# A change to a kernel

A Trainium2 kernel in raw Bass. Each change is traced through the code before it is run; then its result is given, and at the end why.

## The inputs

From the reference program:

~~~python
D_MODEL = 1024
BATCH = 1
SEQ = 512
DEPTH = 2
DEC_BATCH = 8
DEC_SEQ = 1
PAST_LEN = 2048
PAGE_SIZE = 128
N_A_LAYERS = DEPTH // 2
N_B_LAYERS = DEPTH - N_A_LAYERS
SSM_GROUP = 16
SSM_GROUPS = D_MODEL // SSM_GROUP
SSM_STATE = 64
DT_MIN = 0.001
DT_MAX = 0.1
N_HEADS = 16
QK_NOPE = 64
QK_ROPE = 32
V_HEAD = 64
Q_LORA = 512
KV_LORA = 256
ROPE_THETA = 10000.0
Q_BLOCK = 128
SM_SCALE = 1.0 / math.sqrt(QK_NOPE + QK_ROPE)
NEG_INF = -1e30
PEER_HEADS = 8
N_KEYS = 128
N_EXPERTS = N_KEYS * N_KEYS
PEER_D_KEY = 256
PEER_TOPK = 16
PEER_TOKEN_BLOCK = 128
EPS = 1e-6
kernel_name = "yoco_s5_mla_peer_adaln_step"
~~~

The reference program's inputs, by name, type and shape:

~~~text
x_prompt: float32 [1, 512, 1024]
x_sample: float32 [8, 1, 1024]
state_ssm_re: float32 [1, 8, 64, 64]
state_ssm_im: float32 [1, 8, 64, 64]
cache_kv_latent: float32 [160, 128, 256]
cache_k_rope: float32 [160, 128, 32]
page_table: int32 [8, 16]
c_prompt: float32 [1, 1024]
c_sample: float32 [8, 1024]
w_mod: float32 [2, 1024, 6144]
b_mod: float32 [2, 6144]
g_norm: float32 [2, 2, 1024]
ssm_a_re: float32 [1, 64, 64]
ssm_a_im: float32 [1, 64, 64]
ssm_log_dt: float32 [1, 64]
ssm_b_re: float32 [1, 64, 64, 16]
ssm_b_im: float32 [1, 64, 64, 16]
ssm_c_re: float32 [1, 64, 16, 64]
ssm_c_im: float32 [1, 64, 16, 64]
ssm_d: float32 [1, 1024]
ssm_w_glu: float32 [1, 1024, 2048]
w_mod_kv: float32 [1024, 2048]
b_mod_kv: float32 [2048]
g_kv_norm: float32 [1024]
w_dkv: float32 [1024, 256]
g_ckv: float32 [256]
w_kr: float32 [1024, 32]
w_ukv: float32 [256, 16, 128]
w_dq: float32 [1, 1024, 512]
g_cq: float32 [1, 512]
w_uq: float32 [1, 512, 1536]
w_o: float32 [1, 1024, 1024]
peer_w_q: float32 [2, 1024, 2048]
peer_keys: float32 [2, 8, 2, 128, 128]
peer_u: float32 [2, 16384, 1024]
peer_v: float32 [2, 16384, 1024]
w_mod_final: float32 [1024, 2048]
b_mod_final: float32 [2048]
g_final: float32 [1024]
~~~

## The kernel

This version passes the check below. Parts that the changes do not touch are left out, as marked.

~~~python
from contextlib import ExitStack
import numpy as np
import concourse.bass as bass
from concourse import mybir
F32 = mybir.dt.float32
I32 = mybir.dt.int32
U32 = mybir.dt.uint32
ALU = mybir.AluOpType
ACT = mybir.ActivationFunctionType
AX = mybir.AxisListType
P = 128
D = 1024
# ... lines 13 to 15 left out
NB = 8
NC9 = 1 + NB
EPS = 1e-6
G = 64
GP = 16
N = 64
TC = 8
CH = SEQ // TC
UC = CH + 2 * NB
# ... lines 25 to 27 left out
TOPK = 16
HQ = PH * 2 * P
N_EXP = N_KEYS * N_KEYS
RING = 6
# ... lines 32 to 47 left out
def program(nc, a):
    with ExitStack() as ctx:
# ... lines 50 to 55 left out
        psum = ctx.enter_context(nc.psum_tensor("psum", [P, 8, 512], F32))
        def at(off, n, p0=0, p1=P):
            assert off + n <= ARENA, (off, n)
            return arena[p0:p1, off:off + n]
# ... lines 60 to 66 left out
        x3s_dram = scratch("xs_after_attention", (NB, D))
        x2_dram = scratch("x_after_layer0", (SEQ, D))
        x2s_dram = scratch("xs_after_layer0", (NB, D))
        o = 0
# ... lines 71 to 76 stand in the diff
        MODB = o; o += 2 * MB
        LAMT = o; o += 8 * (G // 2)
        ST0 = o; o += 2 * (G // 2) * NB
# ... lines 80 to 85 left out
        BL = o; o += G * P
# ... lines 87 to 104 left out
        ident = at(IDENT, P)
# ... lines 106 to 144 left out
        s_in = sem("inputs_loaded")
# ... lines 146 to 198 left out
        def row_no(passes, stage, j):
            slot = row_slot(stage, j)
            before = sum(row_slot(q, m) == slot for q in passes[:passes.index(stage)] for m in range(5))
            return 16 * (before + sum(row_slot(stage, m) == slot for m in range(j + 1)))
# ... lines 203 to 217 left out
        def pairs(eng, first, last, pair):
# ... lines 219 to 221 left out
            with eng.Fori(first // 2 + (first == 0), last // 2) as i:
# ... lines 223 to 236 left out
        RINGP = o; o += RING * 2 * D
        XT = o; o += 2 * D
        HT = o; o += 2 * D
# ... lines 240 to 242 left out
        PMOD = o; o += 6 * D
# ... lines 244 to 246 left out
        CAND = o; o += 256
        ONEH = CAND; o += 256
        BV = o; o += PH * TOPK
# ... lines 250 to 256 stand in the diff
        IDXP = DOTS + 4 * P
        assert IDXP + 2 * P <= R32_END
        FMOD = o; o += 2 * D
        FG = o; o += D
        HSP = o; o += D
# ... lines 262 to 277 stand in the diff
        s_pw = sem("peer_weights_loaded")
        s_pmod = sem("peer_mods_loaded")
        s_pmr = sem("peer_mods_ready")
# ... lines 281 to 286 left out
        s_psc = sem("key_scores_copied")
# ... lines 288 to 293 left out
        landed = [sem(f"expert_row_landed{r}") for r in range(RING)]
        freed = [sem(f"expert_row_used{r}") for r in range(RING)]
        s_dg = sem("weight_diagonals_ready")
        s_yp = sem("peer_sum_closed")
        s_yr = sem("peer_sum_read")
# ... lines 299 to 304 left out
        def slots_of(t):
            return P if t % 5 < 4 else SGRP
# ... lines 307 to 309 left out
        def peer_plan(layer):
            t0 = 5 * layer
            plan = []
            def prep(t, extra, m0):
                for m, what in enumerate(("squares", "means", "roots", "norm", "shifted")):
                    extra[m0 + m].append((what, t))
                extra[m0 + 7].append(("turn", t, 0))
                extra[m0 + 8].append(("turn", t, 1))
                extra[m0 + 9].append(("turned", t))
                for m in range(4):
                    for q in range(4):
                        extra[m0 + 11 + 5 * m + q].append(("query", t, m, q))
                    extra[m0 + 16 + 5 * m].append(("queried", t, m))
                    extra[m0 + 18 + 5 * m].append(("score", t, m))
                    extra[m0 + 20 + 5 * m].append(("scored", t, m))
            first = [[] for _ in range(64)]
            prep(t0, first, 0)
            for steps in first[:21]:
                plan += steps
            plan += [("top", t0, 0, part) for part in range(6)]
            plan += [("shift", t0, 0, 1), ("exps", t0, 0, 1), ("gates", t0, 0, 1)]
            for b in range(5):
                t = t0 + b
                extra = [[] for _ in range(slots_of(t))]
                if b == 0:
                    for m, steps in enumerate(first[21:36]):
                        extra[m // 3] += steps
                    for h in range(1, PH):
                        for part in range(6):
                            extra[6 * h + part - 5].append(("top", t0, h, part))
                        extra[6 * h].append(("shift", t0, h, h + 1))
# ... lines 341 to 352 stand in the diff
                    at_ += 22
                    gap = 1.3 if b == 0 else 1.5 if b == 3 else 1.75
                    for m in range(6 * PH):
                        extra[at_ + int(gap * m)].append(("top", t + 1, *divmod(m, 6)))
                    at_ += int(gap * 6 * PH)
                    extra[at_].append(("shift", t + 1, 0, PH))
                    extra[at_ + 1].append(("exps", t + 1, 0, PH))
# ... lines 360 to 366 stand in the diff
        PLAN = [peer_plan(layer) for layer in range(2)]
        NORMS = ([("s5", 0)] + [("peer0", step[1]) for step in PLAN[0] if step[0] == "squares"]
                 + [("attention", j) for j in range(5)]
                 + [("peer1" if step[0] == "squares" else "final", step[1] - 5) for step in PLAN[1]
                    if step[0] in ("squares", "fsquares")])
        EXPS = [step for plan in PLAN for step in plan if step[0] == "exps"]
# ... lines 373 to 383 left out
        SUB = o; o += 1 + NB
# ... lines 385 to 399 left out
        MH = o; o += 2 * D
# ... lines 401 to 502 left out
        FMODS = PMOD
        FSQ = PTMP
        def out_no(t):
            return t + 1 if t < 5 else 5 + 2 * (t - 5) + 1
        block = ctx.enter_context(nc.Block())
# ... lines 508 to 514 stand in the diff
                    w = a["w_mod"][bass.ds(2 * i + b, 1), :, :].rearrange("o p n -> (o p) n")
                    for k in range(2):
                        if not fresh:
                            sp.wait_ge(s_modmm[b], 2 * i - 1 + k)
# ... lines 519 to 522 left out
                pairs(sp, first, last, pair)
# ... lines 524 to 545 left out
            for b in range(NB):
                for k, rows in enumerate((slice(0, GP), slice(P - GP, P))):
                    sp.dma_start(u2[rows, :, CH + k * NB + b], hsv[:, :, b],
# ... lines 549 to 587 left out
            def peer_loads(layer):
                c0 = (layer * 6 + 3) * D
                sp.dma_start(at(PMOD, 3 * D), mod_dram[0:1, c0:c0 + 3 * D].partition_broadcast(P)
                             ).then_inc(s_pmod, 16)
                sp.dma_start(at(PMOD + 3 * D, 3 * D, 0, NB), mod_dram[1:NC9, c0:c0 + 3 * D]).then_inc(s_pmod, 16)
# ... lines 593 to 604 left out
            def peer_tiles(layer, x_in, xs_in, x_out, xs_out, meanwhile=None):
# ... lines 606 to 617 left out
                t0 = 5 * layer
# ... lines 619 to 629 left out
                for b in range(5):
# ... lines 631 to 636 left out
                    if b == 3:
                        ts_ = t0 + 4
                        sp.wait_ge(s_ph, ts_ + 1)
                        sp.dma_start(ph_dram, at(HT + (ts_ % 2) * D, D, 0, NB)).then_inc(s_shs, 16)
# ... lines 641 to 676 left out
            def attention_sync():
                def gains(rows):
                    sp.dma_start(at(MHT, D, 0, rows), a["g_kv_norm"].partition_broadcast(rows)).then_inc(s_mm1, 16)
# ... lines 680 to 689 left out
                for dst, src, rows in ((WK, "w_k", P), (WV, "w_v", P), (WKT, "w_kt", NOPE)):
                    n_ = a[src].shape[1]
                    sp.dma_start(at(dst, n_, 0, rows), a[src]).then_inc(s_lw, 16)
# ... lines 693 to 741 left out
        def _(pool):
# ... lines 743 to 767 left out
            def gather(t, m, ix):
                n_ = slot_no(t, m)
                r = n_ % RING
                if n_ >= RING:
                    pool.wait_ge(freed[r], n_ // RING)
                pool.indirect_dma_start(ring[r], None, a[f"peer_uv{t // 5}"],
                                        bass.IndirectOffsetOnAxis(ap=ix, axis=0)).then_inc(landed[r], 16)
            def peer_gathers(layer):
                for t in range(5 * layer, 5 * layer + 4):
                    idx = at(IDXP + (t % 2) * P, P).bitcast(I32)
                    for m in range(P):
                        if m % TOPK == 0:
                            pool.wait_ge(s_idx, 8 * t + m // TOPK + 1)
# ... lines 781 to 785 left out
            def attention_pool():
# ... lines 787 to 790 left out
                rows = at(SUB + 1, NB).bitcast(I32)
# ... lines 792 to 808 left out
        def _(act):
# ... lines 810 to 814 left out
            act.wait_ge(s_in, 32)
            act.activation(at(U2 + NPAR, KD * NC9), at(SILU, KD * NC9), ACT.Exp, scale=-1.0).then_inc(s_silu, 1)
# ... lines 817 to 821 left out
            act.activation(small[7], small[6], ACT.Sin, scale=-1.0, bias=stat[:, 60:61]).then_inc(s_sin, 1)
            def mod_evac(first, last):
                def pair(i, b, fresh=False):
# ... lines 825 to 827 left out
                    for q in range(4):
                        ins = act.activation(at(MODO + b * MB + MQ4 * q, MQ4, R32, R32 + NC9), mod_bank(b, q), ACT.Copy)
# ... lines 830 to 833 left out
                pairs(act, first, last, pair)
# ... lines 835 to 845 left out
            for key in [k for k in ROUNDS if WHO[k[0]] == "A"]:
# ... lines 847 to 849 left out
                ps = half(no)
                if kind == "u":
                    for s in range(2):
                        ins = act.activation(
                            u2[64 * s:64 * s + 64, RG * r:RG * (r + 1), 0:CH].rearrange(
                                "p (b g) c -> p b g c", b=4),
                            ps[0:64].rearrange("p b (g c) -> p b g c", g=4)[:, :, :, 64 * s:64 * s + 64], ACT.Copy)
                        if s == 0:
                            link(ins)
                elif kind == "k":
                    if r >= 2:
                        act.wait_ge(s_toep[r - 2], 16 * TC)
                    ins = act.activation(ksb[r % 2].rearrange("p (b g) m -> p b (g m)", b=4), ps[0:GP], ACT.Copy)
                else:
                    if r >= 2:
                        act.wait_ge(s_mm, round_no[("i", r - 2)] + 1)
                    ins = act.activation(minb[r % 2].rearrange("p (b g) m -> p b (g m)", b=4), ps, ACT.Copy)
# ... lines 867 to 870 left out
            for gp in range(2):
                act.activation(hxv[0:64, gp], hpv[64 * gp:64 * gp + 64, 0], ACT.Copy).then_inc(s_hx, 1)
# ... lines 873 to 877 left out
            for j in range(5):
                rows = P if j < 4 else NB
# ... lines 880 to 882 left out
                act.activation(zt[j % 2][:, :, 0:rows],
                               psum[:, 2 * (j % 2):2 * (j % 2) + 2, :].rearrange(
                                   "p b (k t) -> p (b k) t", k=4)[:, :, 0:rows], ACT.Copy).then_inc(s_zc, 1)
                for q in range(4):
# ... lines 887 to 890 left out
                    act.activation(gate[m % 2][0:rows], psum[0:rows, 4 + m % 2, 256:512],
# ... lines 892 to 903 left out
                act.wait_ge(s_ms, norm_no(f"peer{t // 5}", t % 5))
                act.activation(stat[0:R, 2 + t % 2:3 + t % 2], stat[0:R, 2 + t % 2:3 + t % 2], ACT.Sqrt
                               ).then_inc(s_rt, 1)
# ... lines 907 to 913 stand in the diff
                act.wait_ge(s_pq, 4 * t + m + 1)
# ... lines 915 to 921 stand in the diff
                act.wait_ge(s_ps, 4 * t + m + 1)
# ... lines 923 to 929 stand in the diff
                act.wait_ge(s_bv, exp_no(t, h0))
                act.activation(bv, bv, ACT.Exp).then_inc(s_ex, 1)
            def expert_weight(t, m):
                n_ = slot_no(t, m)
                col = at(DOTS + (t % 2) * 2 * P + m, 1)
                wcol = at(DOTS + (t % 2) * 2 * P + P + m, 1)
# ... lines 936 to 938 left out
                if t % 5 < 4:
                    if m == 0:
                        act.wait_ge(s_g, exp_no(t, 0))
                    if t % 5 == 0 and m and m % TOPK == 0:
                        act.wait_ge(s_g, exp_no(t, m // TOPK))
                    gate_ = at(PG + (t % 2) * P + m, 1)
                else:
                    if m == 0:
                        act.wait_ge(s_gs, 16 * (t // 5 + 1))
                    gate_ = at(GS + m, 1)
# ... lines 949 to 955 stand in the diff
                j, R = t - 5, rows_of(t)
                act.wait_ge(s_xn, out_no(t))
                act.activation(at(FSQ, D, 0, R), at(XT + (t % 2) * D, D, 0, R), ACT.Square,
# ... lines 959 to 963 left out
            def peer_act(layer):
                for what, *which in PLAN[layer]:
                    if what == "squares":
                        peer_squares(*which)
                    elif what == "roots":
                        peer_roots(*which)
                    elif what == "turned":
                        peer_turned(*which)
                    elif what == "queried":
                        peer_queried(*which)
                    elif what == "scored":
                        peer_scored(*which)
                    elif what == "exps":
                        peer_exps(*which)
                    elif what == "slot":
                        expert_weight(*which)
                    elif what == "fsquares":
                        final_squares(*which)
                    elif what == "froots":
# ... lines 983 to 991 left out
            def input_copies(j):
                R = rows5(j)
                for m, (ready, done) in enumerate(((s_tx, s_txc),) * 2):
# ... lines 995 to 997 left out
                    act.activation(mht[m][:, :, 0:R], psum[:, 2 * m:2 * m + 2, :].rearrange(
                        "p b (k t) -> p (b k) t", k=4)[:, :, 0:R], ACT.Copy).then_inc(done, 1)
# ... lines 1000 to 1009 left out
            def latent_copies(j):
                R = rows5(j)
                cols = slice(P * j, P * j + R)
                act.wait_ge(s_tl, 2 * j + 1)
                link(act.activation(ckvt[:, :, cols], psum[:, 6, 0:2 * P].rearrange(
                    "p (c t) -> p c t", c=2)[:, :, 0:R], ACT.Copy))
                act.activation(at(KRT + P * j, R, NOPE, QKD), psum[NOPE:QKD, 6, 2 * P:2 * P + R], ACT.Copy
                               ).then_inc(s_tlc, 1)
                act.wait_ge(s_tl, 2 * j + 2)
                act.activation(at(MCQT, QL).rearrange("p (k t) -> p k t", k=4)[:, :, 0:R],
                               psum[:, 7, :].rearrange("p (k t) -> p k t", k=4)[:, :, 0:R], ACT.Copy
                               ).then_inc(s_tlc, 1)
                act.wait_ge(s_q, j + 1)
                act.activation(at(MQ, NH * QKD, 0, R), psum[0:R, 0:3, :].rearrange("p b n -> p (b n)"), ACT.Copy
                               ).then_inc(s_qc, 1)
                act.wait_ge(s_tqh, j + 1)
                dst = qtm[0:QKD, :, cols] if j < 4 else qts[0:QKD]
                act.activation(dst, psum[0:QKD, 0:4, :].rearrange("p b (h t) -> p (b h) t", h=4)[:, :, 0:R],
                               ACT.Copy).then_inc(s_tqhc, 1)
            def attention_act():
# ... lines 1030 to 1039 left out
                act.activation(qlt.rearrange("p c b h -> p c h b"),
                               psum[:, 5, 0:2 * NH * NB].rearrange("p (c h b) -> p c h b", c=2, h=NH), ACT.Copy
                               ).then_inc(s_qlc, 1)
                for h in range(0, NH, 2):
                    act.wait_ge(s_ktp, h // 2 + 1)
                    act.activation(kt_[0:NOPE, h, :], psum[0:NOPE, h // 2 % 4, :], ACT.Copy).then_inc(s_kta, 1)
                for n_ in range(NTILE * NH):
# ... lines 1047 to 1051 left out
                    act.activation(at(PP + (n_ % 2) * SEQ, w), psum[:, n_ % 2, 0:w], ACT.Exp, scale=SM_SCALE,
# ... lines 1053 to 1076 left out
            def cache_copy(eng, b, q, copy, done):
# ... lines 1078 to 1081 left out
                copy(krts[NOPE:QKD, 512 * q:512 * (q + 1)], psum[0:ROPE, 4 + q % 2, :], ACT.Copy).then_inc(done, 1)
# ... lines 1083 to 1086 left out
        def _(dve):
# ... lines 1088 to 1184 left out
            for gp in range(2):
                rows = slice(64 * gp, 64 * gp + 64)
# ... lines 1187 to 1218 left out
            for r in range(NR):
                no = round_no[("i", r)]
                dve.wait_ge(s_mm, no + 1)
                ps = half(no)[:, :, 0:4 * UC].rearrange("p b (g c) -> p b g c", g=4)
                for k in range(2):
                    for gp in range(2):
                        src = ps[64 * k:64 * k + 64, :, gp:4:2, :]
                        rows = slice(64 * gp, 64 * gp + 64)
# ... lines 1227 to 1275 left out
            for r in range(NR):
                no = round_no[("y", r)]
                dve.wait_ge(s_mm, no + 1)
                ps = half(no).rearrange("p b (g t q) -> p (b g) t q", g=4, t=TC)
# ... lines 1280 to 1283 left out
                dve.tensor_tensor(ys, ys, ps[64:64 + NB, :, 0, :], ALU.add).then_inc(s_evV, 1)
            dve.wait_ge(s_x5, 48 + 16 * 5)
            for j in range(5):
                rows = P if j < 4 else NB
                tb = glu_t[j % 2]
                for q in range(4):
                    m = 4 * j + q
                    dve.wait_ge(s_sg, m + 1)
                    dve.tensor_tensor(tb[0:rows, 256 * q:256 * (q + 1)], psum[0:rows, 4 + m % 2, 0:256],
                                      gate[m % 2][0:rows], ALU.mult).then_inc(s_ga, 1)
                dve.wait_ge(s_ga, 4 * (j + 1))
                ga = mod_a if j < 4 else at(BL + 5 * D, D, 0, NB)
                tt(tb[0:rows], tb[0:rows], ga, ALU.mult)
                xr = at(BL + j * D, D, 0, rows)
                dve.tensor_tensor(xr, xr, tb[0:rows], ALU.add).then_inc(s_x1, 1)
# ... lines 1299 to 1305 left out
            def peer_norm(t):
                R = rows_of(t)
                st = stat[0:R, 2 + t % 2:3 + t % 2]
                x, h = at(XT + (t % 2) * D, D, 0, R), at(HT + (t % 2) * D, D, 0, R)
                sc = at(PMOD + (D if R == P else 4 * D), D, 0, R)
# ... lines 1311 to 1313 left out
            def peer_shifted(t):
                R = rows_of(t)
                h, sh = at(HT + (t % 2) * D, D, 0, R), at(PMOD + (0 if R == P else 3 * D), D, 0, R)
# ... lines 1317 to 1334 left out
            def peer_top(t, h, part):
                R = rows_of(t)
                topv = at(TOPV, 2 * TOPK, 0, R).rearrange("p (s k) -> p s k", s=2)
                topi = at(TOPI, 2 * TOPK, 0, R).bitcast(U32).rearrange("p (s k) -> p s k", s=2)
                topf = at(TOPI + 32, 2 * TOPK, 0, R).rearrange("p (s k) -> p s k", s=2)
                cand = at(CAND, TOPK * TOPK, 0, R)
                bp = at(BP, TOPK, 0, R).bitcast(U32)
                pairs3 = [R, TOPK, TOPK]
                ab = at(AB, 2 * TOPK, 0, R)
                oh = at(ONEH, 512, 0, R).rearrange("p (k m) -> p k m", m=TOPK)
                if part == 0:
                    dve.wait_ge(s_psc, 4 * t + h // 2 + 1)
                if part < 2:
                    best16([(ssb[0:R, 2 * h + s, :], topv[:, s], topi[:, s]) for s in range(2)], part)
                elif part == 2:
                    both(dve.tensor_copy(topf, topi),
                         dve.tensor_tensor(cand.rearrange("p (a b) -> p a b", a=TOPK),
                                           topv[:, 0].unsqueeze(2).to_broadcast(pairs3),
                                           topv[:, 1].unsqueeze(1).to_broadcast(pairs3), ALU.add))
                    best16([(cand, at(BV + h * TOPK, TOPK, 0, R), bp)], 0)
                elif part == 3:
                    best16([(cand, at(BV + h * TOPK, TOPK, 0, R), bp)], 1)
                elif part == 4:
                    abi = at(AB + 32, 2 * TOPK, 0, R).bitcast(U32)
                    both(dve.tensor_scalar(abi[:, 0:TOPK], bp, 4, None, ALU.logical_shift_right),
                         dve.tensor_scalar(abi[:, TOPK:2 * TOPK], bp, TOPK - 1, None, ALU.bitwise_and))
                    link(dve.tensor_copy(ab, abi))
                    tt(oh, ab.unsqueeze(2).to_broadcast([R, 2 * TOPK, TOPK]),
                       iota16[0:R].unsqueeze(1).to_broadcast([R, 2 * TOPK, TOPK]), ALU.is_equal)
                else:
                    halves = [oh[:, s * TOPK:(s + 1) * TOPK] for s in range(2)]
# ... lines 1366 to 1368 left out
                    idx = at(IDXP + (t % 2) * P + h * TOPK, TOPK, 0, R).bitcast(I32)
                    dve.scalar_tensor_tensor(out=idx, in0=ab[:, 0:TOPK], scalar=float(N_KEYS),
                                             in1=ab[:, TOPK:2 * TOPK], op0=ALU.mult, op1=ALU.add).then_inc(s_idx, 1)
                    dve.wait_ge(s_idx, 8 * t + h + 1)
            def peer_shift(t, h0, h1):
                R, n_ = rows_of(t), h1 - h0
                bv = at(BV + h0 * TOPK, n_ * TOPK, 0, R).rearrange("p (h k) -> p h k", h=n_)
                mx = at(CAND, n_, 0, R)
                link(dve.tensor_copy(mx, bv[:, :, 0]))
                dve.tensor_tensor(bv, bv, mx.unsqueeze(2).to_broadcast([R, n_, TOPK]), ALU.subtract
                                  ).then_inc(s_bv, 1)
            def peer_gates(t, h0, h1):
                R, n_ = rows_of(t), h1 - h0
                bv = at(BV + h0 * TOPK, n_ * TOPK, 0, R).rearrange("p (h k) -> p h k", h=n_)
                g = at(PG + (t % 2) * P + h0 * TOPK, n_ * TOPK, 0, R).rearrange("p (h k) -> p h k", h=n_)
# ... lines 1384 to 1388 left out
                dve.tensor_tensor(g, bv, sums.unsqueeze(2).to_broadcast([R, n_, TOPK]), ALU.mult).then_inc(s_g, 1)
            def expert_dot(t, m):
                n_ = slot_no(t, m)
                r = n_ % RING
                h = at(HT + (t % 2) * D, D) if t % 5 < 4 else at(HSP, D)
                u = ring[r][:, 0:D]
                if t % 5 == 4 and m == 0:
                    dve.wait_ge(s_shb, 16 * NB * (t // 5 + 1))
# ... lines 1397 to 1413 stand in the diff
                dve.wait_ge(s_sq, norm_no("final", j))
                dve.tensor_scalar(stat[0:R, 45 + j:46 + j], stat[0:R, 40 + j:41 + j], 1.0 / D, EPS, ALU.mult,
                                  ALU.add).then_inc(s_ms, 1)
# ... lines 1417 to 1435 left out
            def peer_dve(layer):
                t0 = 5 * layer
                dve.wait_ge(s_pmod, 48 * (layer + 1))
                for m in (1, 4):
                    R = P if m == 1 else NB
                    sc = at(PMOD + m * D, D, 0, R)
# ... lines 1442 to 1448 left out
                for what, *which in PLAN[layer]:
                    if what == "means":
                        peer_means(*which)
                    elif what == "norm":
                        peer_norm(*which)
                    elif what == "shifted":
                        peer_shifted(*which)
                    elif what == "top":
                        peer_top(*which)
                    elif what == "shift":
                        peer_shift(*which)
                    elif what == "gates":
                        peer_gates(*which)
                    elif what == "slot":
                        expert_dot(*which)
                    elif what == "out":
                        peer_out(*which)
                    elif what == "added":
                        peer_added(*which)
                    elif what == "fmeans":
                        final_means(*which)
                    elif what == "final":
                        final_norm(*which)
                    elif what == "shifted_out":
# ... lines 1473 to 1535 left out
            def attention_dve():
# ... lines 1537 to 1579 left out
                for b in range(NB + 1):
# ... lines 1581 to 1593 left out
                    if b >= 1:
                        c = b - 1
                        dve.wait_ge(s_cT, c + 1)
                        ps = psum[:, 6, 0:17 * NH].rearrange("p (r h) -> p r h", r=17)
                        link(dve.tensor_copy(pts[:, 0:16], ps[:, 0:16]))
                        dve.tensor_copy(pts[0:NB, 16], ps[0:NB, 16]).then_inc(s_cTc, 1)
# ... lines 1600 to 1639 left out
            def attention_out(j):
                R = rows5(j)
                x = at(MX + (j % 2) * D, D, 0, R)
                ga = at(MH + (0 if j < 4 else D), D, 0, R)
# ... lines 1644 to 1653 left out
        def _(pe):
            def mod_products(first, last, places):
                def pair(i, b, fresh=False):
# ... lines 1657 to 1660 left out
                    for k in range(KD):
                        for q in range(4):
                            ins = pe.matmul(mod_bank(b, q), silu[:, k, :], w[k // 4][:, k % 4, MQ4 * q:MQ4 * (q + 1)],
                                            start=(k == 0), stop=False, skip_group_check=True)
                        if k == KD // 2 - 1:
                            ins.then_inc(s_modmm[b], 1)
                    for q in range(4):
                        ins = pe.matmul(mod_bank(b, q), ones[0:1, 0:NC9], at(MODB + b * MB + MQ4 * q, MQ4, 0, 1),
                                        start=False, stop=True, skip_group_check=True)
                    ins.then_inc(s_modmm[b], 1)
                pairs(pe, first, last, pair)
# ... lines 1672 to 1677 left out
            for no, (kind, r) in enumerate(ROUNDS):
                if no >= 2:
                    wait_copied(pe, ROUNDS[no - 2])
                ps = half(no)
                if kind == "u" and r == 0:
                    pe.wait_ge(s_in, 32)
# ... lines 1684 to 1699 left out
                for gl in range(RG):
                    g = RG * r + gl
                    bank, slot = gl // 4, gl % 4
                    last = slot == 3
                    if kind == "u":
                        ins = pe.transpose(ps[0:64, bank, P * slot:P * (slot + 1)],
                                           h5[:, g].rearrange("p j q -> p (j q)"), ident)
                    elif kind == "k":
                        ins = pe.matmul(ps[0:GP, bank, P * slot:P * (slot + 1)], bl[:, g, TC - 1, :],
                                        cl[:, g, 0:TC, :], start=True, stop=True)
                    elif kind == "m":
                        ins = pe.transpose(ps[:, bank, P * slot:P * (slot + 1)],
                                           bl[:, g].rearrange("p s q -> p (s q)"), ident)
                    elif kind == "i":
                        ins = pe.matmul(ps[:, bank, UC * slot:UC * (slot + 1)], minb[r % 2][:, gl, :], u2[:, g, :],
                                        start=True, stop=True)
                    else:
                        out = ps[0:CH + NB, bank, P * slot:P * (slot + 1)]
# ... lines 1718 to 1721 left out
            for j in range(5):
                rows = P if j < 4 else NB
# ... lines 1724 to 1727 left out
                for k in range(KD):
                    ins = pe.transpose(psum[:, 2 * (j % 2) + k // 4, P * (k % 4):P * (k % 4) + rows],
                                       z[:, P * k:P * (k + 1)], ident[0:rows, 0:rows])
                ins.then_inc(s_zt, 1)
                pe.wait_ge(s_zc, j + 1)
                for q in range(4):
# ... lines 1734 to 1739 left out
                    for k in range(KD):
                        ins = pe.matmul(psum[0:rows, 4 + m % 2, :], zt[j % 2][:, k, 0:rows],
                                        wglu[:, k, :], start=(k == 0), stop=(k == KD - 1))
                    ins.then_inc(s_gm, 1)
            def peer_turn(t, half_):
                R = rows_of(t)
                h = at(HT + (t % 2) * D, D, 0, R)
                if half_ == 0:
                    pe.wait_ge(s_ph, t + 1)
# ... lines 1749 to 1755 stand in the diff
            def peer_query(t, m, q):
                R = rows_of(t)
                if q == 0:
# ... lines 1759 to 1761 left out
                        pe.wait_ge(s_pqc, 4 * t + m - 1)
                    if m == 0 and t % 5 == 0:
                        pe.wait_ge(s_pw, 48 * (t // 5 + 1))
# ... lines 1765 to 1771 stand in the diff
                    ins.then_inc(s_pq, 1)
            def peer_score(t, m):
                R = rows_of(t)
                n_ = 4 * t + m
                pe.wait_ge(s_pqc, n_ + 1)
# ... lines 1777 to 1795 stand in the diff
                    pe.sem_inc(s_yp, 1)
            def peer_pe(layer):
                for what, *which in PLAN[layer]:
                    if what == "turn":
                        peer_turn(*which)
                    elif what == "query":
                        peer_query(*which)
                    elif what == "score":
                        peer_score(*which)
                    elif what == "slot":
                        expert_value(*which)
            def input_transposes(j):
# ... lines 1808 to 1810 left out
                for m in range(2):
                    pe.wait_ge(s_hin, 2 * j + m + 1)
                    h = at(MH + m * D, D, 0, R)
                    for k in range(KD):
                        ins = pe.transpose(psum[:, 2 * m + k // 4, P * (k % 4):P * (k % 4) + R],
                                           h[:, P * k:P * (k + 1)], ident[0:R, 0:R])
# ... lines 1817 to 1827 left out
            def head_queries(j):
# ... lines 1829 to 1833 left out
                for c in range(2):
                    pe.transpose(psum[:, 6, P * c:P * c + R], kvr[:, P * c:P * (c + 1)], ident[0:R, 0:R])
                pe.transpose(psum[0:QKD, 6, 2 * P:2 * P + R], kvr[:, KVC - QKD:KVC], ident[0:R, 0:R]
                             ).then_inc(s_tl, 1)
                pe.wait_ge(s_kvr, 2 * j + 2)
                for k in range(QL // P):
                    ins = pe.transpose(psum[:, 7, P * k:P * k + R], at(MCQ + P * k, P, 0, R), ident[0:R, 0:R])
# ... lines 1841 to 1851 left out
            def head_transposes(j):
                R = rows5(j)
                pe.wait_ge(s_qr, j + 1)
                for h in range(NH):
                    ins = pe.transpose(psum[0:QKD, h // 4, P * (h % 4):P * (h % 4) + R],
                                       at(MQ + QKD * h, QKD, 0, R), ident[0:R, 0:R])
                ins.then_inc(s_tqh, 1)
            def attention_pe():
# ... lines 1860 to 1898 left out
                for n_ in range(NTILE * NH + 2):
                    if n_ < NTILE * NH:
# ... lines 1901 to 1906 left out
                        pe.matmul(psum[:, n_ % 2, P * i:w], ident, at(MASK, P), start=False, stop=True,
                                  skip_group_check=True).then_inc(s_S, 1)
# ... lines 1909 to 1932 left out
                for b in range(NB + 1):
                    if b < NB:
                        ck = CK[b % 2]
                        pe.wait_ge(s_ck[b % 2], 32 * (b // 2 + 1))
                        for q in range(5):
                            if q < 4:
                                pe.wait_ge(s_ctv if q % 2 else s_cta, 2 * b + q // 2) if 2 * b + q // 2 else None
                                for c in range(2):
                                    for r in range(4):
                                        pe.transpose(psum[:, 2 * (q % 2) + c, P * r:P * (r + 1)],
                                                     at(ck + (4 * q + r) * KVL + P * c, P), ident)
                                for r in range(4):
                                    ins = pe.transpose(psum[0:ROPE, 4 + q % 2, P * r:P * (r + 1)],
                                                       at(ck + ROWK + (4 * q + r) * ROPE, ROPE), ident)
# ... lines 1947 to 1950 left out
                    if b >= 1:
# ... lines 1952 to 1955 left out
                        for r in range(17):
                            n_ = P if r < 16 else NB
                            ins = pe.transpose(psum[0:n_, 6, NH * r:NH * (r + 1)], sc[:, P * r:P * r + n_],
                                               ident[0:NH, 0:NH])
# ... lines 1960 to 1970 left out
                        for c in range(2):
                            ins = pe.transpose(psum[:, 7, KVL + NH * c:KVL + NH * (c + 1)],
                                               at(OL + P * c, P, 0, NH), ident[0:NH, 0:NH])
# ... lines 1974 to 1999 left out
            def project(j):
# ... lines 2001 to 2004 left out
                for k in range(KD):
                    ins = pe.transpose(psum[:, 6 + k // 4, P * (k % 4):P * (k % 4) + R], at(OO + P * k, P, 0, R),
                                       ident[0:R, 0:R])
# ... lines 2008 to 2019 left out
def host_inputs(i):
    f = lambda x: np.ascontiguousarray(x)
    i = {k: np.asarray(v) for k, v in i.items()}
    arr = {}
# ... lines 2024 to 2030 stand in the diff
    twice = lambda x: np.concatenate([x, x], 0)
    cols = [twice(i["ssm_a_re"][0].T), twice(i["ssm_a_im"][0].T), np.broadcast_to(i["ssm_log_dt"][0][None], (P, G))]
    for n in ("ssm_b_re", "ssm_b_im"):
        cols.append(twice(i[n][0].transpose(1, 0, 2).reshape(N, G * GP)))
    for n in ("ssm_c_re", "ssm_c_im"):
        cols.append(twice(i[n][0].transpose(2, 0, 1).reshape(N, G * GP)))
    arr["s5_par"] = f(np.concatenate(cols, 1))
# ... lines 2038 to 2041 left out
    st = np.stack([i["state_ssm_re"][0], i["state_ssm_im"][0]])
# ... lines 2043 to 2048 left out
    for l in range(2):
        arr[f"peer_uv{l}"] = np.concatenate([i["peer_u"][l], i["peer_v"][l]], 1)
    arr["w_dkv"] = f(np.concatenate([i["w_dkv"], i["w_kr"]], 1).reshape(KD, P, KVL + ROPE).transpose(1, 0, 2)
# ... lines 2052 to 2059 left out
    inv = (np.float32(10000.0) ** (-np.arange(0, ROPE, 2, dtype=np.float32) / np.float32(ROPE))).astype(np.float32)
    pos = np.concatenate([np.arange(SEQ), np.full(P, PAST)]).astype(np.float32)
    ang = pos[:, None] * inv
    cs = np.stack([np.cos(ang), np.sin(ang)], 1).astype(np.float32).reshape(5, P, ROPE).transpose(1, 0, 2)
    mask = np.where(np.arange(P)[None] <= np.arange(P)[:, None], 0, -1e30)
    smask = np.tile(np.where(np.eye(NB) > 0, 0, -1e30).reshape(1, -1), (P, 1))
    arr["rope_mask"] = np.concatenate([cs.reshape(P, -1), mask, smask, np.arange(P)[:, None] % 8], 1
                                      ).astype(np.float32)
    arr["pages"] = f(np.repeat(i["page_table"], 8, 1).T).astype(np.int32)
# ... lines 2069 to 2091 left out
~~~

## The check

Each version is built for the chip and then run in the instruction-level simulator with its race detector on. The run must end, and the outputs must be finite and agree with the reference within bounds. A version can fail by a data race, a semaphore race, a deadlock, NaN or inf, wrong values, a read of memory that it has not written, or a refusal by the build. The simulator fills memory that was never written with NaN and refuses most reads of bytes that still belong to an earlier tile. The race detector takes semaphore waits and drains, with what follows from them, as order. Queue order serves between TensorE's matmuls and transposes, except in the row-tile case below; on another engine it does not order a compute instruction's write after an earlier compute instruction's read, whatever the distance. It also counts as data races, when nothing orders them, two engines on one PSUM bank and 32-partition quadrant, reads included; two matmuls from different row tiles of one tiling mode into one bank and quadrant; and two Pool instructions in which different Q7 cores both read or both write the same 16 partitions, the cores being counted from each operand's start partition. A wait on an engine's compute instruction covers its earlier compute instructions. Most reads of SBUF or PSUM bytes last written under another tensor's name are refused, padding included.

## Change 1, to the kernel above

~~~diff
--- before.py
+++ after.py
@@ -71,6 +71,7 @@
         IDENT = o; o += P
         IOTA = o; o += TOPK
         SEL = o; o += NB
+        EYE = o; o += 32
         SILU = o; o += KD * NC9
         ONES = o; o += 16
         STAT = o; o += 64
@@ -250,7 +251,7 @@
         BP = o; o += 32
         AB = o; o += 64
         PG = o; o += 2 * P
-        DIAG = o; o += RING * P
+        DIAG = o; o += RING * 32
         IXS = o; o += SGRP
         GS = o; o += SGRP
         DOTS = LAMT
@@ -262,16 +263,19 @@
         assert o <= ARENA, o
         def rows_of(t):
             return P if t % 5 < 4 else NB
-        def acc_of(t):
-            return psum[:, 6:8, :] if t % 2 else psum[:, 0:2, :]
+        def acc_of(t, i, c):
+            q = 32 * (2 * (t % 2) + c)
+            return psum[q:q + 32, i, :]
+        def sums_read(t):
+            return sum(8 if k % 5 < 4 else 1 for k in range(t + 1))
         wq = at(WQ, KD * HQ).rearrange("p (m k n) -> p m k n", m=4, k=KD)
         keys = at(KEYS, 2 * PH * P).rearrange("p (h n) -> p h n", h=2 * PH)
         ring = [at(RINGP + r * 2 * D, 2 * D) for r in range(RING)]
         qt = [at(QT + i * 4 * P, 4 * P).rearrange("p (h t) -> p h t", h=4) for i in range(2)]
         htr = at(HTR, D).rearrange("p (k t) -> p k t", k=KD)
         ssb = at(SSB, 2 * PH * P).rearrange("p (h n) -> p h n", h=2 * PH)
-        diag = at(DIAG, RING * P).rearrange("p (r n) -> p r n", r=RING)
-        iota16, sel8 = at(IOTA, TOPK), at(SEL, NB)
+        diag = at(DIAG, RING * 32).rearrange("p (r n) -> p r n", r=RING)
+        iota16, sel8, eye32 = at(IOTA, TOPK), at(SEL, NB), at(EYE, 32)
         idx_dram = nc.dram_tensor("sample_idx", (NB, P), I32, kind="Internal").ap()
         gw_dram = scratch("sample_gates", (NB, P))
         ph_dram = scratch("peer_sample_in", (NB, D))
@@ -341,12 +345,12 @@
                         extra[6 * h + 1].append(("exps", t0, h, h + 1))
                         extra[6 * h + 2].append(("gates", t0, h, h + 1))
                 if b:
-                    k = 2 if b < 4 else 1
-                    extra[k].append(("out", t - 1))
-                    extra[k + 1].append(("added", t - 1))
+                    for i in range(4):
+                        extra[1 + i].append(("out", t - 1, i))
+                    extra[5].append(("added", t - 1))
                     if layer:
                         for m, what in enumerate(("fsquares", "fmeans", "froots", "final", "shifted_out")):
-                            extra[k + 2 + m].append((what, t - 1))
+                            extra[min(6 + m, slots_of(t) - 1)].append((what, t - 1))
                 if b < 4:
                     at_ = 40 if b == 0 else 10
                     prep(t + 1, extra, at_)
@@ -360,7 +364,7 @@
                     extra[at_ + 2].append(("gates", t + 1, 0, PH))
                 for m in range(slots_of(t)):
                     plan += extra[m] + [("slot", t, m)]
-            plan += [("out", t0 + 4), ("added", t0 + 4)]
+            plan += [("out", t0 + 4, 0), ("added", t0 + 4)]
             if layer:
                 plan += [(what, t0 + 4) for what in ("fsquares", "fmeans", "froots", "final", "shifted_out")]
             return plan
@@ -508,7 +512,7 @@
         @block.sync
         def _(sp):
             sp.dma_start(at(SILU, KD * NC9), a["c_t"]).then_inc(s_in, 16)
-            sp.dma_start(at(IDENT, P + TOPK + NB), a["consts"]).then_inc(s_in, 16)
+            sp.dma_start(at(IDENT, P + TOPK + NB + 32), a["consts"]).then_inc(s_in, 16)
             sp.dma_start(par, a["s5_par"]).then_inc(s_par, 16)
             def mod_loads(first, last, places):
                 def pair(i, b, fresh=False):
@@ -907,7 +911,7 @@
             def peer_turned(t):
                 R = rows_of(t)
                 act.wait_ge(s_pt, t + 1)
-                act.activation(htr[:, :, 0:R], psum[:, 2:4, :].rearrange("p b (k t) -> p (b k) t", k=4)[:, :, 0:R],
+                act.activation(htr[:, :, 0:R], psum[:, 4:6, :].rearrange("p b (k t) -> p (b k) t", k=4)[:, :, 0:R],
                                ACT.Copy).then_inc(s_ptc, 1)
             def peer_queried(t, m):
                 R = rows_of(t)
@@ -915,7 +919,7 @@
                 if 4 * t + m >= 2:
                     act.wait_ge(s_ps, 4 * t + m - 1)
                 act.activation(qt[m % 2][:, :, 0:R],
-                               psum[:, 2 + m % 2, :].rearrange("p (h t) -> p h t", h=4)[:, :, 0:R],
+                               psum[:, 4 + m % 2, :].rearrange("p (h t) -> p h t", h=4)[:, :, 0:R],
                                ACT.Copy).then_inc(s_pqc, 1)
             def peer_scored(t, m):
                 R = rows_of(t)
@@ -923,7 +927,7 @@
                 if t:
                     act.wait_ge(s_idx, 8 * (t - 1) + 2 * m + 2)
                 act.activation(ssb[0:R, 4 * m:4 * m + 4, :].rearrange("p h n -> p (h n)"),
-                               psum[0:R, 4 + m % 2, :], ACT.Copy).then_inc(s_psc, 1)
+                               psum[0:R, 6 + m % 2, :], ACT.Copy).then_inc(s_psc, 1)
             def peer_exps(t, h0, h1):
                 R = rows_of(t)
                 bv = at(BV + h0 * TOPK, (h1 - h0) * TOPK, 0, R)
@@ -949,7 +953,7 @@
                 act.activation(wcol, col, ACT.Copy, scale=gate_).then_inc(s_gl, 1)
                 act.wait_ge(s_gl, 2 * n_ + 2)
                 if t % 5 < 4:
-                    act.activation(diag[:, n_ % RING, :], ident, ACT.Copy, scale=wcol).then_inc(s_dg, 1)
+                    act.activation(diag[:, n_ % RING, :], eye32, ACT.Copy, scale=wcol).then_inc(s_dg, 1)
                 else:
                     act.activation(diag[:, n_ % RING, 0:NB], sel8, ACT.Copy, scale=wcol).then_inc(s_dg, 1)
             def final_squares(t):
@@ -1397,17 +1401,22 @@
                 dve.wait_ge(landed[r], 16 * (n_ // RING + 1))
                 dve.scalar_tensor_tensor(out=u, in0=u, scalar=1.0, in1=h, op0=ALU.mult, op1=ALU.mult,
                                          accum_out=at(DOTS + (t % 2) * 2 * P + m, 1)).then_inc(s_dots, 1)
-            def peer_out(t):
+            def peer_out(t, i):
                 R = rows_of(t)
-                y = at(HT + (t % 2) * D, D, 0, R)
-                ga = at(PMOD + (2 if R == P else 5) * D, D, 0, R)
-                ps = acc_of(t)[0:R].rearrange("p b n -> p (b n)")
-                dve.wait_ge(s_yp, t + 1)
-                dve.tensor_tensor(y, ps, ga, ALU.mult).then_inc(s_yr, 1)
+                if i == 0:
+                    dve.wait_ge(s_yp, t + 1)
+                for c in range(2):
+                    r, cols = slice(32 * i, 32 * i + 32), 512 * c
+                    if t % 5 < 4:
+                        dve.tensor_tensor(at(HT + (t % 2) * D + cols, 512, r.start, r.stop), acc_of(t, i, c),
+                                          at(PMOD + 2 * D + cols, 512, r.start, r.stop), ALU.mult).then_inc(s_yr, 1)
+                if t % 5 == 4:
+                    dve.tensor_tensor(at(HT + (t % 2) * D, D, 0, R), psum[0:R, 0:2, :].rearrange("p b n -> p (b n)"),
+                                      at(PMOD + 5 * D, D, 0, R), ALU.mult).then_inc(s_yr, 1)
             def peer_added(t):
                 R = rows_of(t)
                 y, x = at(HT + (t % 2) * D, D, 0, R), at(XT + (t % 2) * D, D, 0, R)
-                dve.wait_ge(s_yr, t + 1)
+                dve.wait_ge(s_yr, sums_read(t))
                 dve.tensor_tensor(x, x, y, ALU.add).then_inc(s_xn, 1)
             def final_means(t):
                 j, R = t - 5, rows_of(t)
@@ -1749,7 +1758,7 @@
                     if t:
                         pe.wait_ge(s_pqc, 4 * t)
                 for k in range(4 * half_, 4 * half_ + 4):
-                    ins = pe.transpose(psum[:, 2 + k // 4, P * (k % 4):P * (k % 4) + R], h[:, P * k:P * (k + 1)],
+                    ins = pe.transpose(psum[:, 4 + k // 4, P * (k % 4):P * (k % 4) + R], h[:, P * k:P * (k + 1)],
                                        ident[0:R, 0:R])
                 if half_:
                     ins.then_inc(s_pt, 1)
@@ -1765,7 +1774,7 @@
                     if m == 2 and t % 5 == 0:
                         pe.wait_ge(s_lw, LATE_Q[t // 5])
                 for k in range(KD):
-                    ins = pe.matmul(psum[:, 2 + m % 2, P * q:P * q + R],
+                    ins = pe.matmul(psum[:, 4 + m % 2, P * q:P * q + R],
                                     wq[:, m, k, P * q:P * (q + 1)], htr[:, k, 0:R],
                                     start=(k == 0), stop=(k == KD - 1))
                 if q == 3:
@@ -1777,19 +1786,26 @@
                 if n_ >= 2:
                     pe.wait_ge(s_psc, n_ - 1)
                 for q in range(4):
-                    ins = pe.matmul(psum[0:R, 4 + m % 2, P * q:P * (q + 1)], qt[m % 2][:, q, 0:R],
+                    ins = pe.matmul(psum[0:R, 6 + m % 2, P * q:P * (q + 1)], qt[m % 2][:, q, 0:R],
                                     keys[:, 4 * m + q, :], start=True, stop=True)
                 ins.then_inc(s_ps, 1)
             def expert_value(t, m):
                 R, n_ = rows_of(t), slot_no(t, m)
                 r, last = n_ % RING, m == slots_of(t) - 1
-                acc = acc_of(t)[0:R]
                 if m == 0 and t >= 2:
-                    pe.wait_ge(s_yr, t - 1)
+                    pe.wait_ge(s_yr, sums_read(t - 2))
                 pe.wait_ge(s_dg, n_ + 1)
-                for c in range(2):
-                    ins = pe.matmul(acc[:, c, :], diag[:, r, 0:R], ring[r][:, D + 512 * c:D + 512 * (c + 1)],
-                                    start=(m == 0), stop=last, skip_group_check=True)
+                if t % 5 < 4:
+                    for c in range(2):
+                        for i in range(4):
+                            rows = slice(32 * i, 32 * i + 32)
+                            ins = pe.matmul(acc_of(t, i, c), diag[rows, r, :],
+                                            ring[r][rows, D + 512 * c:D + 512 * (c + 1)],
+                                            start=(m == 0), stop=last, skip_group_check=True)
+                else:
+                    for c in range(2):
+                        ins = pe.matmul(psum[0:R, c, :], diag[:, r, 0:R], ring[r][:, D + 512 * c:D + 512 * (c + 1)],
+                                        start=(m == 0), stop=last, skip_group_check=True)
                 ins.then_inc(freed[r], 1)
                 if last:
                     pe.wait_ge(freed[r], n_ // RING + 1)
@@ -2024,7 +2040,8 @@
     c9 = np.concatenate([i["c_prompt"], i["c_sample"]], 0)
     arr["c_t"] = f(c9.T.reshape(KD, P, NC9).transpose(1, 0, 2)).reshape(P, KD * NC9)
     arr["consts"] = np.concatenate([np.eye(P), np.tile(np.arange(TOPK), (P, 1)),
-                                    np.arange(P)[:, None] // 16 == np.arange(NB)[None]], 1).astype(np.float32)
+                                    np.arange(P)[:, None] // 16 == np.arange(NB)[None],
+                                    np.arange(P)[:, None] % 32 == np.arange(32)[None]], 1).astype(np.float32)
     w = np.concatenate([i["w_mod"][0], i["w_mod"][1], i["w_mod_kv"], i["w_mod_final"]], 1)
     arr["w_mod"] = f(w.reshape(KD, P, NMB, MB).transpose(2, 1, 0, 3)).reshape(NMB, P, KD * MB)
     arr["b_mod"] = np.concatenate([i["b_mod"][0], i["b_mod"][1], i["b_mod_kv"], i["b_mod_final"]]).reshape(NMB, MB)
~~~

### Trace

1. Hunks in order.
 - 71: `EYE`, 32 columns after `SEL`.
 - 250: `DIAG` shrinks from 128 to 32 columns per ring slot.
 - 262: `acc_of(t, i, c)` is `psum[q:q+32, i, :]` with q = 32*(2*(t%2)+c); new `sums_read`; `diag` view; `eye32`.
 - 341, 360: the plan has `out` in four steps at slots 1 to 4, `added` at 5, final-norm steps from 6; the sample tile has one `out`.
 - 508, 2024: `consts` DMA and host array gain 32 columns.
 - 907 to 923, 1749 to 1777: turn and query use banks 4, 5; score uses 6, 7.
 - 949: the diagonal comes from `eye32`.
 - 1397: `peer_out(t, i)` and the `s_yr` counts.
 - 1786: `expert_value` has eight 32-row matmuls for prompt tiles, two full-row ones into `psum[0:R, c, :]` for the sample tile.

2. Constants. `IDENT`, `IOTA`, `SEL`, `EYE` are consecutive offsets, and the DMA moves P + TOPK + NB + 32 columns. The host concatenates widths 128, 16, 8, 32 in that order. `eye32[p, n]` is 1 where p % 32 == n. The arena changes by +32 - 6*96 = -544 columns at this point, so space closes in the peer layout.

3. Arithmetic of a prompt tile. `diag[p, r, n]` is w[p] where n = p % 32. Row tile i reads partitions 32i to 32i+31 of both diagonal and ring row, so output row n of bank i is token 32i+n. `peer_out` stores `acc_of(t, i, c)` at partitions 32i, columns 512c. The mapping is right, and each matmul output is 512 fp32, one bank.

4. Do two row tiles share a bank and quadrant? Row tile i always writes bank i, for both c. Tile i = 0 writes bank 0, i = 3 bank 3, so no two row tiles meet. The two c values take different quadrants of the bank. With `start=(m == 0)` the cleared region is bank x written quadrant, as the Trainium skill's PSUM page states, so the c = 1 start leaves the c = 0 bits alone. Closed by `psum[q:q + 32, i, :]`.

5. Does one increment on the last matmul cover the ring reads of the other row tiles? The Trainium skill's TensorE page states that matmuls finish in program order across tiles, so `ins.then_inc(freed[r], 1)` on c = 1, i = 3 covers the eight. `s_yp` is raised after `pe.wait_ge(freed[r], n_ // RING + 1)`.

6. Counts on `s_yr`. A prompt tile gives 4 * 2 = 8, a sample tile 1. `sums_read(0)` = 8, `sums_read(3)` = 32, `sums_read(4)` = 33, `sums_read(7)` = 57, `sums_read(8)` = 65, `sums_read(9)` = 66. `peer_added(t)` waits for its own tile's last write. For the sample tile, only `("out", t0 + 4, 0)` is planned, which passes the i == 0 wait and gives one increment. Counts agree.

7. Operands of the new VectorE read, t = 0, i = 3, c = 1: PSUM partitions 32 to 63 of bank 3, `PMOD` at partitions 96 to 127, output `HT` at 96 to 127. One tensor comes from PSUM and one from SBUF, so the rule about two SBUF inputs in different quadrants is not touched. `PMOD + 2 * D` is filled on all 128 partitions by `partition_broadcast(P)`. Steps i = 1 to 3 have no wait, but they follow i = 0, which waited `s_yp`.

8. Plan indices. `sel8` groups partitions by 16, so 8 sample rows of 128 experts make 8 slots if SGRP is 128/16; its line is left out. Then `extra` for b = 4 has indices 0 to 7: outs 1 to 4, added 5, fsquares 6, the rest at min(6+m, 7) = 7. In range. For b = 1 to 3 the final steps fall at 6 to 10, appended before `prep(t + 1, extra, 10)`, so `shifted_out` of t - 1 precedes `squares` of t + 1. `NORMS` is derived from the same plan.

9. Banks of turn, query and score against the accumulators. Banks 4 to 7 are disjoint from accumulator banks 0 to 3. The `s_ptc`, `s_pqc` and `s_psc` readers move with them. On entry to layer 0 the GLU sums in banks 4, 5 are read by VectorE before `peer_norm`, and `peer_turn` waits `s_ph`. Closed.

10. Accumulator reuse between tiles. Even t owns quadrants 0 and 1 of banks 0 to 3; odd t owns 2 and 3. The write of tile t at m = 0 waits only for `sums_read(t - 2)`, which is enough when neighbours are disjoint. t = 2 waits 8, before overwriting t = 0. t = 3 against t = 2: quadrants 2, 3 against 0, 1, disjoint.

11. The sample tile does not follow parity: it writes `psum[0:R, c, :]`, partitions 0 to 7 of banks 0 and 1, quadrant 0, for both layers. Layer 0 has t = 4. Its predecessor t = 3 is odd and sits in quadrants 2 and 3, and `sums_read(2)` = 24 covers the earlier quadrant 0 sums. t = 4 is clean. t = 6, the next peer tile in quadrant 0, waits `sums_read(4)` = 33, also clean against t = 4.

12. Layer 1 has t = 9. Its predecessor t = 8 is even: `acc_of(8, 0, 0)` is `psum[0:32, 0, :]` and `acc_of(8, 1, 0)` is `psum[0:32, 1, :]`. The sample matmuls write partitions 0 to 7 of exactly these. The wait at m = 0 is `s_yr` >= `sums_read(7)` = 57, met when tile 7 has been read. Tile 8's reads give 58 to 65, so this wait does not cover them.

13. Does another chain order them? Slot (9, 0) on TensorE waits `s_dg`, raised by ScalarE after the product of slot (9, 0), which VectorE issues in `expert_dot(9, 0)`. In the plan, `extra[0]` plus slot 0 comes before `extra[1]`, where `("out", 8, 0)` stands. So the VectorE dot that releases the matmul precedes the read of tile 8's sums. The read of bank 1, `("out", 8, 1)`, is at slot 2, later still. The ScalarE wait `s_gs` at m = 0 concerns sample gates, and the DVE wait `s_shb` concerns the spread sample rows; neither is raised by `peer_out`.

14. The reverse direction: `peer_out(8, 0)` waits `s_yp` >= 9, raised after tile 8's last slot. Nothing makes it precede or follow the slot (9, 0) matmuls. TensorE goes directly from tile 8's last slot to slot (9, 0). The write with `start=True` and the VectorE read therefore touch the same bytes, bank and quadrant without order. In the old version t = 9 used banks 6, 7 and t = 8 banks 0, 1, so the t - 2 wait sufficed.

15. Weighing: the arithmetic, row-tile banks, constants and counts hold. The fault is the fixed sample accumulator in quadrant 0 at t = 9 against the unread sums of t = 8. It is unordered on every schedule. It could also corrupt tokens 0 to 7 and 32 to 39 of tile 8, but the race detector should meet the unordered pair first. The forecast is a data race between TensorE's slot (9, 0) and VectorE's `peer_out(8, ...)`.

Verdict before the run: it fails with a data race (chance of passing: 4 in 100).

### Result

The version failed with a data race.

~~~text
PsumBankConflict: PSUM bank conflict (core 0): PE WRITE(psum) and the earlier DVE READ(psum) both use PSUM bank 0, partitions 0-31, and nothing orders them: the earlier instruction is DVE instruction #4319 and engine PE is only synchronized with DVE instructions through #4318.
Prior Instruction I-20035 : DVE TensorTensor wait:S[peer_sum_closed]>=9 out=[dt.float32@arena_set+34896:[[53200, 32], [1, 512]]] in=[dt.float32@psum_set:[[4096, 32], [1, 512]], dt.float32@arena_set+41040:[[53200, 32], [1, 512]]] op=AluOpType.mult  update:S[peer_sum_read]++1
Current Instruction I-34225 :  PE Matmult wait:S[weight_diagonals_ready]>=1033 out=[dt.float32@psum_set:[[4096, 8], [1, 512]]] in=[dt.float32@arena_set+21584:[[53200, 128], [1, 512]], dt.float32@arena_set+48304:[[53200, 128], [1, 8]]] start_tensor_calc=True stop_tensor_calc=False tile_size=(128, 32) tile_position=(0, 0) 
~~~

## Trying a fix

Steps 12 to 14 found it. DVE #4319, I-20035, waiting `peer_sum_closed` >= 9, is `peer_out(8, 0)`; PE I-34225, waiting 1033, is slot (9, 0). The sample accumulator must leave tile 8's quadrants, in both `expert_value` and `peer_out`.

~~~diff
--- before.py
+++ after.py
@@ -1412,5 +1412,7 @@
                                           at(PMOD + 2 * D + cols, 512, r.start, r.stop), ALU.mult).then_inc(s_yr, 1)
                 if t % 5 == 4:
-                    dve.tensor_tensor(at(HT + (t % 2) * D, D, 0, R), psum[0:R, 0:2, :].rearrange("p b n -> p (b n)"),
+                    q = 64 * (t % 2)
+                    dve.tensor_tensor(at(HT + (t % 2) * D, D, 0, R),
+                                      psum[q:q + R, 0:2, :].rearrange("p b n -> p (b n)"),
                                       at(PMOD + 5 * D, D, 0, R), ALU.mult).then_inc(s_yr, 1)
             def peer_added(t):
@@ -1804,6 +1806,7 @@
                                             start=(m == 0), stop=last, skip_group_check=True)
                 else:
+                    q = 64 * (t % 2)
                     for c in range(2):
-                        ins = pe.matmul(psum[0:R, c, :], diag[:, r, 0:R], ring[r][:, D + 512 * c:D + 512 * (c + 1)],
+                        ins = pe.matmul(psum[q:q + R, c, :], diag[:, r, 0:R], ring[r][:, D + 512 * c:D + 512 * (c + 1)],
                                         start=(m == 0), stop=last, skip_group_check=True)
                 ins.then_inc(freed[r], 1)
~~~

Tile 9 then writes partitions 64 to 71 of banks 0 and 1, apart from tile 8's quadrants 0 and 1; the last user, tile 7, is covered by `sums_read(7)` = 57. Tile 4 stays in quadrant 0 beside tile 3's 2 and 3. Counts and space are unchanged. The new risks are a VectorE read at partition 64 written to partition 0, a shift the prompt tiles also make, and a later fault hidden behind this one. Chance of passing: 88 in 100.

The patched version passed the check.

The run confirms that tile 9's sums at partitions 64 to 71, and their read into partitions 0 to 7, pass the check; it was not run on a chip. The patch cures the fault, adds no wait and gives up no part of the change. Waiting for `sums_read(t - 1)` at tile 9 would also order the pair, but would give up the overlap with tile 8's reads; that version was not run.

## Why change 1 failed

The rule that decides the case is that two engines may not use one PSUM bank and 32-partition quadrant without order; the check's text and the Trainium skill's PSUM page give it. Before the change `acc_of` protected the sample tile as well: banks 6 and 7 for odd t, 0 and 1 for even. On a chip (not run) an overlap raises `PSUM_COLLISION` with wrong reads, and an early matmul overwrites unread sums.

The trace in hindsight. The cause is the real one. Step 12 decided it, with the count 57 against reads 58 to 65; steps 13 and 14 ruled out another order, and these three hold.

Step 13 rested on left-out lines for ScalarE's wait on the product; the message's "only synchronized with DVE instructions through #4318" supports it. Step 8 guessed 8 slots per sample tile; the wait value 1033 fits that. Step 9 took the order on entry to the peer phase partly from unprinted waits; the patched version keeps those banks and passed, so the check finds no conflict there. The same holds for the row-tile placement of step 4 and the `s_yr` counts of step 6. The run showed no second fault.

To carry over. When accumulators move from banks chosen by parity to quadrants chosen by parity, check where every special-case tile lands for its index in each layer (here 4 and 9). A wait on the reads of tile t - 2 is enough only if tiles t and t - 1 share no bank and quadrant, or if something else orders the matmuls of tile t after the reads of tile t - 1.
